# A change to a kernel

A Trainium2 kernel in raw Bass. Each change is traced through the code before it is run; then its result is given, and at the end why.

## The inputs

From the reference program:

~~~python
D_MODEL = 1024
BATCH = 1
SEQ = 256
DEPTH = 2
BRANCH_WIDTH = 512
N_BRANCHES = 3
SWA_Q_HEADS = 8
SWA_KV_HEADS = 2
SWA_GROUP = SWA_Q_HEADS // SWA_KV_HEADS
SWA_HEAD_DIM = BRANCH_WIDTH // SWA_Q_HEADS
WINDOW = 128
N_BUCKETS = 32
MAX_DISTANCE = 128
CONV_CHANNELS = BRANCH_WIDTH
CONV_WIDTH = 31
MLA_HEADS = 8
MLA_Q_RANK = 256
MLA_KV_RANK = 128
MLA_NOPE_DIM = 64
MLA_ROPE_DIM = 32
MLA_V_DIM = BRANCH_WIDTH // MLA_HEADS
ROPE_THETA = 10000.0
Q_BLOCK = 128
D_FF = 4 * D_MODEL
EPS = 1e-6
NEG_INF = -1e30
IN_SPLIT_SIZES = (
    SWA_Q_HEADS * SWA_HEAD_DIM,
    SWA_KV_HEADS * SWA_HEAD_DIM,
    SWA_KV_HEADS * SWA_HEAD_DIM,
    2 * CONV_CHANNELS,
    MLA_Q_RANK,
    MLA_KV_RANK,
    MLA_ROPE_DIM,
    N_BRANCHES * D_MODEL,
)
IN_COLS = sum(IN_SPLIT_SIZES)
IN_SPLIT_POINTS = tuple(sum(IN_SPLIT_SIZES[: i + 1]) for i in range(len(IN_SPLIT_SIZES) - 1))
DEPTH_2 = 1
GRID_W = 64
CTX_LEN = 256
H_RET = 4
RET_DK = 128
RET_DV = 128
RET_W = H_RET * RET_DV
def setup_inputs(seed=0):
    out = dict(first_inputs(seed))
    for name, value in second_inputs(seed + 1).items():
        if name != "x":
            out[name + "_2"] = value
    return out
def setup_inputs(seed=0):
    import zlib
    import numpy as np
    out = dict(_drawn_inputs(seed))
    spreads = {}
    factors = {'swa_sinks': 5.902,
     'g_q_norm': 4.025,
     'g_kv_norm': 3.303,
     'b_conv_ln': 3.579,
     'norm_mix_post_2': 4.203,
     'norm_ffn_post_2': 6.246,
     'gdn_a_log_2': 2.812,
     'ret_gn_w_2': 4.008,
     'gdn_norm_w_2': 4.677}
    for name, (base, spread) in spreads.items():
        noise = np.random.default_rng([zlib.crc32(name.encode()), seed]).standard_normal(out[name].shape)
        drawn = base * np.exp(spread * noise) if base else spread * noise
        out[name] = jnp.asarray(drawn.astype(out[name].dtype))
    for name, factor in factors.items():
        out[name] = (out[name] * factor).astype(out[name].dtype)
    return out
~~~

## The kernel

This version passes the check below. Parts that the changes do not touch are left out, as marked.

~~~python
from contextlib import ExitStack
import numpy as np
import concourse.bass as bass
import concourse.mybir as mybir
ALU = mybir.AluOpType
ACT = mybir.ActivationFunctionType
AX = mybir.AxisListType
F32 = mybir.dt.float32
I32 = mybir.dt.int32
F32R = mybir.dt.float32r
P = 128
D = 1024
T = 256
KT = D // P
# ... lines 15 to 22 left out
CHUNK = 4096
SLOTS = 4
# ... lines 25 to 29 left out
EXPERTS = 64
# ... lines 31 to 35 left out
MAIN_UNITS = HEAVY + (MIDDLE - HEAVY) // 2 + (EXPERTS - MIDDLE) // 4
SPARE_UNITS = SPARE_BLOCKS // 2
UNITS = MAIN_UNITS + SPARE_UNITS
# ... lines 39 to 52 left out
def unit_order():
    pairs = (MIDDLE - HEAVY) // 2
    groups = {"1": list(range(HEAVY)), "2": list(range(HEAVY, HEAVY + pairs)), "4": list(range(HEAVY + pairs, MAIN_UNITS)),
              "s": list(range(MAIN_UNITS, UNITS))}
    return [groups[size].pop(0) for size in UNIT_SIZES]
ORDER_OF_UNITS = unit_order()
assert sorted(ORDER_OF_UNITS) == list(range(UNITS)) and UNITS % 2 == 0
# ... lines 60 to 81 left out
CP = {}
_at = 0
for _name, _n in (("ident", 128), ("causal", 384), ("band", 384), ("thr", 32), ("rope_freq", 1), ("rope_sign", 1),
                  ("dist", 128), ("tri_f", 128), ("tri_b", 128), ("strict_f", 128), ("strict_b", 128),
                  ("level_f", 4 * 128), ("level_b", 4 * 128), ("unused", 6 * 128), ("row", 128), ("col", 4),
# ... lines 87 to 91 left out
ARENA = 28160
def tables():
# ... lines 94 to 122 left out
    put("row", np.tile(i[None, :].astype(np.float32), (P, 1)))
# ... lines 124 to 140 left out
def build(nc, stream, experts, params_once, params_layer, consts, positions, ctx_t, x_t, small, wt_rows, out):
    with ExitStack() as ctx:
# ... lines 143 to 146 left out
        ps = ctx.enter_context(nc.psum_tensor("ps", [P, 8, 512], F32))
        mem_at = -(-nc.sbuf_base // 32) * 32
        mem = sb("mem", [P, SLOTS * CHUNK + ARENA])
        arena = mem[:, SLOTS * CHUNK:]
        def placed(name, at_, dims, dt=F32R):
            return nc.alloc_sbuf_tensor_at(name, [P, *dims], dt, offset=mem_at + 4 * at_)
# ... lines 153 to 157 left out
        ones = sb("ones", [P, P])
# ... lines 159 to 182 left out
        relu = placed("relu", SLOTS * CHUNK + 22528, [2, 512], F32)
# ... lines 184 to 187 left out
        ARENA_AT = SLOTS * CHUNK
        slot_raw = [placed(f"slot_{n}", CHUNK * n, [CHUNK], F32) for n in range(SLOTS)]
        slot_lo = [placed(f"slot_{n}_rest", CHUNK * n, [CHUNK]) for n in range(SLOTS)]
        w_hi = placed("weights_rounded", ARENA_AT + 16384, [3, CHUNK // 2])
        hm_hi = placed("h_mlp_rounded", ARENA_AT + 26112, [KT, T])
        hm_lo = placed("h_mlp_rest", ARENA_AT + 23552, [KT, T])
        ff_hi = placed("ff_rounded", ARENA_AT, [FF_TILES, T])
        ff_lo = placed("ff_rest", ARENA_AT + 8192, [FF_TILES, T])
# ... lines 196 to 326 left out
        def copy_bias_tile(act, i):
            act.wait_ge(s_bf, i + 1)
            nc.scalar.copy(bias_tile(i), ps[:, 2 + i, :]).then_inc(s_bc, 1)
# ... lines 330 to 397 left out
        h2T = carve(2820, KT, T)
        gu_at = [0, CHUNK, 2 * CHUNK, SLOTS * CHUNK + 4872, SLOTS * CHUNK + 8968]
        dn_at = [SLOTS * CHUNK + 13064 + 2048 * n for n in range(5)] + [SLOTS * CHUNK + 384]
# ... lines 401 to 408 stand in the diff
        h2_lo = [nc.alloc_sbuf_tensor_at("h2_rest_0", [P, D], F32R, offset=bias_at + 8192), placed("h2_rest_1", SLOTS * CHUNK + 23304, [D])]
        pick = [nc.alloc_sbuf_tensor_at(f"pick_{n}", [P, 2, 256], F32R, offset=at_) for n, at_ in enumerate((rope_at, cst_at + 4 * CP["causal"]))]
        give = [nc.alloc_sbuf_tensor_at(f"give_{n}", [P, T], F32R, offset=at_) for n, at_ in enumerate((csil_w_at, cst_at + 4 * CP["causal"] + 2048))]
        y_hi = placed("y_rounded", SLOTS * CHUNK + 2824, [D])
        y_lo = placed("y_rest", SLOTS * CHUNK + 3848, [D])
        hid = carve(27696, 256)
        token_row = carve(2564, T)
        silu_g = carve(24328, 256)
        hidT = carve(24584, 2, 2, P)
        rw = carve(25096, 8, 2, 64)
        table = carve(26120, 2, UNITS)
        token_of = carve(26200, P)
        rank_expert = carve(26328, 64).bitcast(I32)
        spare_rows = rw[:, 7, :, :].rearrange("p a b -> p (a b)")[:, 0:3 * SPARE_BLOCKS].bitcast(I32).rearrange("p (c b) -> p c b", c=3)
        token_id = carve(26392, 2)
# ... lines 424 to 429 left out
        load_of, rank, spare_at = (work[0:EXPERTS, 608 + n:609 + n] for n in range(3))
        part = [work[0:EXPERTS, 612 + n:613 + n] for n in range(4)]
        steps = work[0:EXPERTS, 616:620]
# ... lines 433 to 438 stand in the diff
        spare_f = rw[:, 4, :, :].rearrange("p a b -> p (a b)")[:, 0:3 * SPARE_BLOCKS].rearrange("p (c b) -> p c b", c=3)
        all_parts = match.rearrange("p t j e -> p (t j e)")[:, 512:704].rearrange("p (v e) -> p v e", v=3)
        hid_shared = [hid, carve(27440, 256)]
        y_sum, y_scale = token_of[:, 0:4], token_of[:, 4:6]
        y_norm = mem[:, 3 * CHUNK:3 * CHUNK + 2048].rearrange("p (t n) -> p t n", t=2)
# ... lines 444 to 503 left out
        events = {name: sem(name) for name in (
            "squares", "modulated", "unit_squares", "heads_ready",
            "decay_ready", "ret_keys_scaled", "ret_scores", "ret_scores_decayed",
            "spread", "level_mask", "inverse", "u_copied", "rhs", "w_copied", "spread_q", "vnew", "queries", "tail", "heads_normed", "branch_inputs", "merged2",
            "tables_full", "turned", "gathered", "gate_up_done", "hidden_turned", "down_done",
            "combined", "h2_rounded", "silu_done", "gathered_copied", "hidden_copied", "y_by_scalar",
# ... lines 510 to 514 left out
            "last", "relative", "decays",
# ... lines 516 to 531 left out
        unit_entries = [[n for n, e in enumerate(ENTRIES) if e[0] == i] for i in range(UNITS)]
        for i in range(UNITS):
# ... lines 534 to 539 left out
        def in_free(eng, n):
            if n >= IN_RING:
                eng.wait_ge(E_("gate_up_done"), gate_up_count(ENTRIES[n - IN_RING][0]) if n > IN_RING else 2)
# ... lines 543 to 545 left out
        def E_(name):
            return events[name]
# ... lines 548 to 559 left out
        def over(a, shape):
            return a.broadcast_to(shape)
        def heads_col(a, n=C):
            return a.rearrange("p (h o) -> p h o", o=1).broadcast_to([P, a.shape[1], n])
        def heads_row(a, h=RH):
            return a.rearrange("p (o n) -> p o n", o=1).broadcast_to([P, h, a.shape[1]])
        def second_tensor(pe):
            pend = [SLOTS - 1]
            chunk_at = [LAYERS * LAYER_CHUNKS]
            ones_m = ones[:, :]
# ... lines 570 to 589 left out
            def x_squares(src, first):
                def part(k):
                    pe.wait_ge(E_("squares"), first + k // 2)
# ... lines 593 to 603 left out
            def turn_mod(name, first):
                room(pe, name)
                for i in range(first, first + 4):
                    pe.wait_ge(E_("mod_rows"), i + 1)
                    for f in range(4):
                        o = 2 * (4 * (i - first) + f)
                        mm = nc.tensor.matmul(bank2(name)[:, o:o + 2], mod_row(i)[:, f * P:(f + 1) * P], lane[:, 0:2], start=True, stop=True)
                    mm.then_inc(E_("mod_turned"), 1)
                done(nc.tensor.matmul(bank2(name)[:, 64:66], mod_row(first + 3)[:, 0:P], lane[:, 0:2], start=True, stop=True), name)
# ... lines 613 to 647 left out
            def unit_sums(names, src, first):
                for i, name in enumerate(names):
                    pe.wait_ge(E_("unit_squares"), first + i)
# ... lines 651 to 758 left out
            for i, (q, s) in enumerate(STEPS):
# ... lines 760 to 766 left out
                for d in range(2):
                    pe.wait_ge(E_("spread"), 4 * i + d + 1)
# ... lines 769 to 772 left out
                for d in range(2):
                    if i:
                        heads4(f"KK{q}{s}{d}", keys(d), keys(d))
                    pe.wait_ge(E_("spread"), 4 * i + d + 3)
# ... lines 777 to 850 left out
            def squares_part(first):
                def part(k):
                    pe.wait_ge(E_("squares"), first + k // 2)
# ... lines 854 to 857 left out
                spent()
            stats("mnorm", squares_part(10), KT, T)
            stats("fnorm", squares_part(14), KT, T)
# ... lines 861 to 866 stand in the diff
            GU, XG, Y, ACC = 0, 1, 2, 4
            def weights_in(n, k):
                return gu[n % IN_RING][:, :].rearrange("p (m k c) -> p k m c", m=4, k=KT)[:, k]
# ... lines 870 to 878 left out
            z.then_inc(E_("tables_full"), 1)
            for t in range(2):
                for n in range(2):
# ... lines 882 to 893 stand in the diff
                mm(ps[0:64, 3, 0:2], sel[t], ones[:, 0:2], start=(t == 0), stop=(t == 1))
            for t in range(2):
                mm(ps[:, 3, 64:128], ones_m, sel[t], start=(t == 0), stop=(t == 1))
# ... lines 897 to 903 stand in the diff
                pe.wait_ge(E_("expert_hidden_ready"), t + 1)
# ... lines 905 to 915 stand in the diff
            pe.wait_ge(E_("h2_rest"), 4)
            for t in range(2):
                for n in range(2):
                    for k in range(2):
                        z = mm(wide(ACC + 2 * t + n), hidT[:, t, k, :], weights_out(0, k, n), start=(k == 0), stop=(k == 1))
# ... lines 921 to 927 stand in the diff
            pe.wait_ge(E_("routing"), 8)
            groups = UNITS // 2
            def token_rows(g):
                pe.wait_ge(E_("gathered_copied"), 4 * g)
                for j in range(2):
                    q = ORDER_OF_UNITS[2 * g + j]
                    z = mm(ps[:, XG, j * P:(j + 1) * P], T_("ident", P)[0:UNITS, q:q + 1].broadcast_to([UNITS, P]), token_of[0:UNITS, :], start=True, stop=True)
                z.then_inc(E_("tables_full"), 1)
# ... lines 936 to 948 stand in the diff
                w = P // len(unit_entries[i])
                return slice(w * j, w * (j + 1))
            def gate_up(i):
                g, o = i // 2, (i % 2) * P
                pe.wait_ge(E_("gathered_copied"), 4 * g + 4)
# ... lines 954 to 956 left out
                for k in range(KT):
                    for j, n in enumerate(unit_entries[i]):
                        r = rows_of(i, j)
                        z = mm(wide(GU, r), xg[g % 2][:, k, o + r.start:o + r.stop], weights_in(n, k), start=(k == 0), stop=(k == KT - 1))
                        if k == KT - 1:
                            z.then_inc(E_("gate_up_done"), 1)
# ... lines 963 to 993 left out
            for i in range(UNITS):
# ... lines 995 to 1006 left out
            combine(UNITS - 1)
            for k in range(KT):
                for t in range(2):
                    if k in (0, 4):
                        pe.wait_ge(E_(("y_by_scalar", "y_by_vector")[t]), 2 * UNITS + k // 4 + 1)
# ... lines 1012 to 1018 left out
        def second_scalar(act):
# ... lines 1020 to 1028 left out
            def copy_mod(i):
# ... lines 1030 to 1032 left out
                nc.scalar.copy(mod_row(i), bank2(f"m{i}")).then_inc(E_("mod_rows"), 1)
# ... lines 1034 to 1037 left out
            A(stat2[:, 0:T], stat2[:, 0:T], ACT.Sqrt).then_inc(E_("roots"), 1)
# ... lines 1039 to 1042 left out
            A(stat2[:, T:2 * T], stat2[:, T:2 * T], ACT.Sqrt).then_inc(E_("roots"), 1)
# ... lines 1044 to 1046 left out
            A(stat2[:, 0:T], stat2[:, 0:T], ACT.Sqrt).then_inc(E_("roots"), 1)
# ... lines 1048 to 1064 left out
            for t in (2, 3):
                got(act, f"rq{t}")
                link(nc.scalar.copy(qr[:, t - 2, :, :].rearrange("p h d -> p (h d)"), bank2(f"rq{t}")))
# ... lines 1068 to 1070 left out
            def conv_input(name, dst, dims):
                got(act, name)
                nc.scalar.copy(dst, bank2(name, dims)).then_inc(E_("conv_inputs"), 1)
# ... lines 1074 to 1097 left out
            link(nc.scalar.copy(ab, ps[:, b2("gab"), 0:64].rearrange("p (t c) -> p t c", t=4)))
            read(act, "gab")
            act.sem_inc(E_("copied"), 1)
            def copy_values(t):
                got(act, f"rv{t}")
                link(nc.scalar.copy(vr[:, t, :, :].rearrange("p h d -> p (h d)"), bank2(f"rv{t}")))
# ... lines 1104 to 1108 left out
            for h in range(4):
                act.wait_ge(E_("mean_squares"), h + 4)
                A(l2[h], l2[h], ACT.Sqrt).then_inc(E_("roots"), 1)
            copy_values(0)
            copy_values(1)
            for h in range(4, 6):
                act.wait_ge(E_("mean_squares"), h + 4)
                A(l2[h], l2[h], ACT.Sqrt).then_inc(E_("roots"), 1)
# ... lines 1117 to 1126 left out
            for t in (2, 3):
                got(act, f"krT{t}")
                link(nc.scalar.copy(krT[:, :, (t - 2) * P:(t - 1) * P], bank2(f"krT{t}", 4)))
                read(act, f"krT{t}")
            for t in (2, 3):
                got(act, f"qrT{t}")
                link(nc.scalar.copy(qrT[:, :, (t - 2) * P:(t - 1) * P], bank2(f"qrT{t}", 4)))
# ... lines 1134 to 1136 left out
            for t in range(4):
                got(act, f"gkt{t}")
                link(nc.scalar.copy(gkt[:, t, :, :], bank2(f"gkt{t}", 4)))
# ... lines 1140 to 1147 left out
            def copy_turned_values(t):
                got(act, f"gvt{t}")
                link(nc.scalar.copy(gvt[:, t, :, :], bank2(f"gvt{t}", 4)))
# ... lines 1151 to 1165 left out
            def copy_early(n):
                got(act, f"early{n}")
                link(nc.scalar.copy(early_home(n), bank2(f"early{n}")[:, 0:T]))
                read(act, f"early{n}")
            for t in (2, 3):
                got(act, f"oret{t}")
                link(nc.scalar.copy(o_ret[:, t - 2, :, :], bank2(f"oret{t}", 4)))
                read(act, f"oret{t}")
            act.sem_inc(E_("copied"), 1)
            for i, (q, s) in enumerate(STEPS):
                for d in range(2):
                    g = f"{q}{s}{d}"
                    B = buf[d]
                    act.wait_ge(E_("last"), 2 * i + d + 1)
# ... lines 1180 to 1186 left out
                for n in range(1, 4):
                    for d in range(2):
                        got(act, f"U{n}_{q}{s}{d}")
                        link(nc.scalar.copy(buf[d][U], bank2(f"U{n}_{q}{s}{d}", 4)))
# ... lines 1191 to 1197 left out
                for d in range(2):
                    got(act, f"v{q}{s}{d}")
                    link(nc.scalar.copy(buf[d][MT], bank2(f"v{q}{s}{d}", 4)))
# ... lines 1201 to 1214 left out
            for n in range(2):
                act.wait_ge(E_("mean_squares"), n + 10)
                A(r8, r8, ACT.Sqrt).then_inc(E_("roots"), 1)
# ... lines 1218 to 1229 left out
            A(stat3[:, 0:T], stat3[:, 0:T], ACT.Sqrt).then_inc(E_("roots"), 1)
# ... lines 1231 to 1234 left out
            A(stat3[:, T:2 * T], stat3[:, T:2 * T], ACT.Sqrt).then_inc(E_("roots"), 1)
# ... lines 1236 to 1241 left out
        def experts_scalar(act, link):
            A = nc.scalar.activation
            act.wait_ge(E_("tables_full"), 1)
            A(rw[:, 0, :, :], ps[:, 2, 0:P].rearrange("p (t e) -> p t e", t=2), ACT.Exp, scale=-1.0).then_inc(E_("router_exp"), 1)
            for i in range(4):
                act.wait_ge(E_("turned"), i + 1)
                nc.scalar.copy(h2_hi[i // 2][:, 512 * (i % 2):512 * (i % 2) + 512], ps[:, 4 + i, :]).then_inc(E_("h2_rounded"), 1)
            for t in range(2):
                act.wait_ge(E_("gate_up_done"), t + 1)
                if t:
                    act.wait_ge(E_("expert_hidden_ready"), t)
                A(silu_g, ps[:, t, 0:256], ACT.Silu).then_inc(E_("silu_done"), 1)
            def copy_hidden(dst, bank, n):
                act.wait_ge(E_("hidden_turned"), n)
                nc.scalar.copy(dst, ps[:, bank, 0:256].rearrange("p (k s) -> p k s", k=2)).then_inc(E_("hidden_copied"), 1)
            for t in range(2):
# ... lines 1258 to 1264 stand in the diff
                g = i // 2 + 1
                act.wait_ge(E_("gate_up_done"), gate_up_count(i))
                act.wait_ge(E_("expert_hidden_ready"), i + 2)
                A(silu_g, ps[:, 0, 0:256], ACT.Silu).then_inc(E_("silu_done"), 1)
                if g < UNITS // 2:
                    copy_gathered(g, 2 * (i % 2))
                copy_hidden(hidT[:, 0, :, :], 0, i + 3)
                if g < UNITS // 2:
                    copy_gathered(g, 2 * (i % 2) + 1)
                for half in range(2):
                    act.wait_ge(E_("down_done"), down_count(i, half))
# ... lines 1276 to 1281 stand in the diff
                    z = A(xg[1].rearrange("p k s -> p (k s)")[:, 1024 * t + 512 * half:1024 * t + 512 * half + 512], ps[:, 4 + 2 * t + half, :], ACT.Square,
                          accum_out=y_sum[:, 2 * t + half:2 * t + half + 1])
            z.then_inc(E_("squares"), 1)
            act.wait_ge(E_("mean_squares"), 14)
            A(y_scale, y_scale, ACT.Sqrt).then_inc(E_("roots"), 1)
# ... lines 1287 to 1292 left out
        def sync_tail(sp):
            for s in range(SLOTS):
                sp.wait_ge(used[s], NCHUNK // SLOTS + 1)
            sp.dma_start(gu[0][:, :], experts[EXPERTS, :, 0:CHUNK]).then_inc(in_sem(0), 16)
            sp.dma_start(dn[0][:, :], experts[EXPERTS, :, CHUNK:]).then_inc(out_sem(0), 16)
            sp.wait_ge(E_("routing"), 4)
            for n, (i, kind, r) in enumerate(ENTRIES):
# ... lines 1300 to 1303 left out
                sp.dma_start(gu[n % IN_RING][:, :], experts[bass.ds(e, 1), :, 0:CHUNK].rearrange("a p n -> p (a n)")).then_inc(in_sem(n), 16)
                out_free(sp, n)
                sp.dma_start(dn[n % OUT_RING][:, :], experts[bass.ds(e, 1), :, CHUNK:].rearrange("a p n -> p (a n)")).then_inc(out_sem(n), 16)
# ... lines 1307 to 1310 left out
        def spare_loads(pool):
            rows = experts.rearrange("e p (c n) -> (e p c) n", c=3)
            last = (EXPERTS + 1) * P * 3 - 1
            def load(dst, c, r, s):
                pool.indirect_dma_start(dst, None, rows, bass.IndirectOffsetOnAxis(ap=spare_rows[:, c, r:r + 1], axis=0),
                                        bounds_check=last, oob_is_err=False).then_inc(s, 16)
# ... lines 1317 to 1325 left out
        def second_vector(dve):
            link = Step(dve, E_("vector_step_2"))
            tt, ts, stt = nc.vector.tensor_tensor, nc.vector.tensor_scalar, nc.vector.scalar_tensor_tensor
            cp, red = nc.vector.tensor_copy, nc.vector.tensor_reduce
# ... lines 1330 to 1341 left out
            def add_mod(name, first, last, scales):
                got(dve, name)
                for n in range(2):
                    z = tt(modT[:, first:last, n], bank2(name)[:, 0:2 * (last - first)].rearrange("p (f n) -> p f n", n=2)[:, :, n],
                           b_mod[:, first:last], ALU.add)
# ... lines 1347 to 1382 left out
            for t in range(2):
                cos = heads_row(C2("cos2", 64, 64 * t))
                sin = heads_row(C2("sin2", 64, 64 * t))
                for a in (kr[:, 2 + t, :, :], qr[:, t, :, :]):
# ... lines 1387 to 1391 left out
                    tt(a1, a1, s2, ALU.subtract)
                    link(tt(a2, a2, s1, ALU.add))
            dve.sem_inc(E_("heads_ready"), 1)
            ts(rowb[0], C2("row"), 1.0, None, ALU.add)
            link(ts(rowb[1], C2("row"), -1.0, float(C), ALU.mult, ALU.add))
# ... lines 1397 to 1424 left out
            dt_ = vec[:, VP["dt_bias"]:VP["dt_bias"] + 8].rearrange("p (o c) -> p o c", o=1).broadcast_to([P, 4, 8])
# ... lines 1426 to 1448 left out
            ea = ealog.rearrange("p (o c) -> p o c", o=1).broadcast_to([P, 4, 8])
# ... lines 1450 to 1455 left out
            for n, (q, s, d) in enumerate(RET_STEPS):
                if n == 4:
# ... lines 1458 to 1470 left out
                    link(cp(gcol, ps[:, b2("gcol"), 0:32].rearrange("p (t c) -> p t c", t=4)))
# ... lines 1472 to 1476 left out
                for h in range(4):
                    kvh = bank2(name)[:, h * P:(h + 1) * P]
                    if prev[d] is None:
                        z = cp(dst[:, h, :], kvh)
# ... lines 1481 to 1493 left out
            for d in range(2):
                cp(buf[d][U], heads_col(la[:, tile_of(0, 0, d), 4 * d:4 * d + 4])).then_inc(E_("spread"), 1)
# ... lines 1496 to 1500 left out
            for i, (q, s) in enumerate(STEPS):
                if i:
                    for d in range(2):
                        t = tile_of(q, s, d)
                        e = slice(4 * d, 4 * d + 4)
                        cp(buf[d][U], heads_col(la[:, t, e])).then_inc(E_("spread"), 1)
                for d in range(2):
                    t = tile_of(q, s, d)
                    e = slice(4 * d, 4 * d + 4)
                    cp(buf[d][X], heads_col(beta[:, t, e])).then_inc(E_("spread"), 1)
                    tt(be[d], beta[:, t, e], egcol[:, t, e], ALU.mult)
                for d in range(2):
# ... lines 1513 to 1520 left out
                    cp(glast[d], lastcol)
                    tt(etail[d], lastcol, gcol[:, t, e], ALU.subtract)
                    link(tt(B[PT], Gr, heads_col(gcol[:, t, e]), ALU.subtract))
                    read(dve, "Gr" + g)
                    dve.sem_inc(E_("last"), 1)
# ... lines 1526 to 1542 left out
                for d in range(2):
                    B = buf[d]
                    tt(B[XT], heads_row(T_("ident", P)), B[MT], ALU.subtract)
                for n in range(4):
                    for d in range(2):
                        B = buf[d]
                        g = f"{n}_{q}{s}{d}"
                        if n == 0:
                            got(dve, "U" + g)
                            link(tt(B[X], heads_row(T_("ident", P)), bank2("U" + g, 4), ALU.subtract))
# ... lines 1553 to 1571 left out
                    for w in range(2) if n else ():
                        for d in range(2):
                            name = f"W{w}{n}_{q}{s}{d}"
                            got(dve, name)
                            link(tt(walk[d], buf[d][XT], bank2(name, 4), ALU.subtract))
                            read(dve, name)
                            dve.sem_inc(E_("inverse"), 1)
                    for d in range(2) if n else ():
                        B = buf[d]
                        g = f"{n}_{q}{s}{d}"
                        if n < 3:
                            got(dve, "XU" + g)
                            link(tt(B[X], B[X], bank2("XU" + g, 4), ALU.subtract))
                            read(dve, "XU" + g)
                        got(dve, "UX" + g)
                        link(tt(B[XT], B[XT], bank2("UX" + g, 4), ALU.subtract))
# ... lines 1588 to 1594 left out
                if q:
                    for d in range(2):
                        t = tile_of(q, s, d)
                        got(dve, f"v{q}{s}{d}")
                        link(cp(buf[d][XT], heads_col(la[:, t, 4 * d:4 * d + 4])))
# ... lines 1600 to 1605 left out
                    for d in range(2):
# ... lines 1607 to 1609 left out
                        if s == 0:
                            link(cp(o, bank2(f"o{q}{s}{d}", 4)))
# ... lines 1612 to 1622 left out
            for n, o in enumerate((o_ret, o_gdn)):
                o3 = o.rearrange("p t h d -> p (t h) d")
                q3 = oh.rearrange("p t h d -> p (t h) d")
                col = lambda a: a.rearrange("p (g o) -> p g o", o=1).broadcast_to([P, 8, C])
                if n == 0:
                    link(red(r8b, o3, AX.X, ALU.add))
                    link(ts(r8b, r8b, 1.0 / C, None, ALU.mult))
                    link(tt(o3, o3, col(r8b), ALU.subtract))
# ... lines 1631 to 1682 left out
            sc, bi, wt = rw[:, 0, :, :], rw[:, 1, :, :], rw[:, 2, :, :]
            link(ts(sc, sc, 1.0, None, ALU.add))
            link(nc.vector.reciprocal(sc, sc))
            rb = vec[:, VP["router_bias"]:VP["router_bias"] + 64].rearrange("p (o e) -> p o e", o=1).broadcast_to([P, 2, 64])
            link(tt(bi, sc, rb, ALU.add))
            for t in range(2):
                for g in range(8):
                    z = nc.vector.max(rw[:, 3 + t, g // 8, 8 * g:8 * g + 8], bi[:, t, 8 * g:8 * g + 8])
            link(z)
            for t in range(2):
                top = rw[:, 3 + t, 0, :].rearrange("p (g r) -> p g r", r=8)
                gs, m8, keep = rw[:, 5, t, 0:8], rw[:, 5, t, 8:16], rw[:, 5, t, 16:24]
# ... lines 1695 to 1698 left out
                cand = rw[:, 6, t, :]
                link(tt(cand.rearrange("p (g r) -> p g r", r=8), bi[:, t, :].rearrange("p (g r) -> p g r", r=8),
                        keep.rearrange("p (g o) -> p g o", o=1).broadcast_to([P, 8, 8]), ALU.add))
                link(nc.vector.max(m8, cand))
                link(nc.vector.match_replace(rw[:, 7, t, :], m8, cand, -3e38))
                link(ts(bi[:, t, :], rw[:, 7, t, :], -2e38, None, ALU.is_lt))
                link(tt(wt[:, t, :], bi[:, t, :], sc[:, t, :], ALU.mult))
                ssum = rw[:, 5, t, 32:33]
                link(red(ssum, wt[:, t, :], AX.X, ALU.add))
# ... lines 1708 to 1714 stand in the diff
            row, E = C2("row"), slice(0, EXPERTS)
            ts(token_id[:, 0:1], C2("col", 1), 1.0, None, ALU.add)
            ts(token_id[:, 1:2], C2("col", 1), 129.0, None, ALU.add)
            ts(token_row[:, 0:P], row, 1.0, None, ALU.add)
            ts(token_row[:, P:T], row, 129.0, None, ALU.add)
            cp(expert_id[E, 0, :], C2("col", 1)[E].broadcast_to([EXPERTS, P]))
            link(ts(expert_id[E, 1, :], C2("col", 1)[E].broadcast_to([EXPERTS, P]), -1000.0, None, ALU.add))
            dve.wait_ge(E_("tables_full"), 2)
            cp(load_of, ps[0:EXPERTS, 3, 0:1])
            cp(loads, ps[:, 3, 64:128])
            link(cp(place, ps[:, 3, 128:256].rearrange("p (t e) -> p t e", t=2)))
            ts(scr[0], loads[E], load_of, None, ALU.is_gt)
            link(ts(scr[1], loads[E], load_of, None, ALU.is_equal))
# ... lines 1728 to 1730 left out
            ts(by_rank, row[E, 0:EXPERTS], rank, None, ALU.is_equal)
# ... lines 1732 to 1739 left out
            link(ts(steps, row[E, 0:4], float(BLOCK), cap, ALU.mult, ALU.add))
            link(ts(steps, steps, load_of, None, ALU.is_lt))
            link(red(spare_n[E, 0:1], steps, AX.X, ALU.add))
            link(cp(spare_n[E, 1:2], spare_n[E, 0:1]))
# ... lines 1744 to 1747 left out
            def hidden(dst, src, bank, weight, n):
                dve.wait_ge(E_("silu_done"), n)
                if weight is None:
                    tt(dst, src, ps[:, bank, 256:512], ALU.mult).then_inc(E_("expert_hidden_ready"), 1)
# ... lines 1752 to 1757 stand in the diff
            ts(scr[0][:, 0:SPARE_BLOCKS], row[E, 0:SPARE_BLOCKS], spare_at, None, ALU.is_ge)
            ts(by_spare, row[E, 0:SPARE_BLOCKS], part[1], None, ALU.is_lt)
            link(ts(part[2], spare_at, float(BLOCK), float(P * MAIN_UNITS), ALU.mult, ALU.add))
            link(tt(by_spare, by_spare, scr[0][:, 0:SPARE_BLOCKS], ALU.mult))
# ... lines 1762 to 1768 stand in the diff
            link(ts(spare_f[:, 0, :], ps[:, 2, 320:320 + SPARE_BLOCKS], 1000.0, float(3 * P), ALU.add, ALU.mult))
            ts(p3, C2("col", 1), 3.0, None, ALU.mult)
            link(cp(all_parts, ps[:, 2, 64:256].rearrange("p (v e) -> p v e", v=3)))
            for c in (2, 1, 0):
                z = ts(spare_f[:, c, :], spare_f[:, 0, :], p3, float(c), ALU.add, ALU.add)
# ... lines 1774 to 1779 stand in the diff
            link(tt(rw[:, 3, :, :], rw[:, 3, :, :], both(2), ALU.mult))
            link(stt(place, place, 1.0, rw[:, 3, :, :], ALU.add, ALU.add))
            link(tt(place, place, bi, ALU.mult))
# ... lines 1783 to 1785 left out
            for t in range(2):
                z = tt(match[:, t, :, :], place[:, t, :].rearrange("p (o e) -> p o e", o=1).broadcast_to([P, 8, EXPERTS]),
                       slot[:, t, :].rearrange("p (j o) -> p j o", o=1).broadcast_to([P, 8, EXPERTS]), ALU.is_equal)
            link(z)
            for t in range(2):
                z = tt(match[:, t, :, :], match[:, t, :, :], wt[:, t, :].rearrange("p (o e) -> p o e", o=1).broadcast_to([P, 8, EXPERTS]), ALU.mult)
            link(z)
            slots = slot.rearrange("p t j -> p (t j)")
# ... lines 1794 to 1812 stand in the diff
            def picks(g):
                dve.wait_ge(E_("tables_full"), 7 + g)
                for t in range(2):
                    z = ts(pick[g % 2][:, t, :], ps[:, 1, 0:256], token_id[:, t:t + 1], None, ALU.is_equal)
                z.then_inc(E_("picks_ready"), 1)
            picks(0)
            for i in range(UNITS):
                q = ORDER_OF_UNITS[i]
                if i % 2 == 0 and i // 2 + 1 < UNITS // 2:
                    picks(i // 2 + 1)
                hidden(hid, silu_g, 0, table[:, 1, q:q + 1], i + 3)
                if i >= 2:
                    dve.wait_ge(E_("combined"), i - 1)
                ts(give[i % 2][:, :], token_row, table[:, 0, q:q + 1], None, ALU.is_equal).then_inc(E_("gives_ready"), 1)
                for half in range(2):
                    dve.wait_ge(E_("y_by_scalar"), 2 * i + half + 1)
                    o = slice(512 * half, 512 * half + 512)
                    tt(y_lo[:, o], ps[:, 2 + half, :], y_hi[:, o].bitcast(F32), ALU.subtract).then_inc(E_("y_by_vector"), 1)
# ... lines 1831 to 1862 left out
        def _(pe):
            ones_m = ones[:, :]
# ... lines 1865 to 1876 left out
            for l in range(LAYERS):
# ... lines 1878 to 2056 left out
                def three(o, n, k, lo, x_hi, x_lo, start, stop, first):
                    pe.wait_ge(s_wl, at(l, 32, n + 1))
                    hi = w_hi[:, n % 3, k * P:(k + 1) * P]
                    if first:
# ... lines 2061 to 2064 left out
                    if first and n:
# ... lines 2066 to 2105 left out
        def gate_conv_var(act, l):
            act.wait_ge(s_var, at(l, 3, 3))
            nc.scalar.activation(stat[:, 0, :], stat[:, 0, :], ACT.Sqrt).then_inc(s_std, 1)
# ... lines 2109 to 2113 left out
        def _(act):
            link = Step(act, a_chain)
            for l in range(LAYERS):
# ... lines 2117 to 2127 left out
                nc.scalar.activation(stat[:, 0, :], stat[:, 0, :], ACT.Sqrt).then_inc(s_std, 1)
# ... lines 2129 to 2133 left out
                nc.scalar.copy(kv[:, :, :], pair("kv")).then_inc(free[bank_of("kv")], 1)
# ... lines 2135 to 2139 left out
                nc.scalar.copy(cqT[:, :, :], pair("cq")).then_inc(free[bank_of("cq")], 1)
                wait_full(act, "ckv", l)
                nc.scalar.activation(csq[:, 2, :], pair("ckv")[:, 0, :], ACT.Square).then_inc(s_cq, 1)
                nc.scalar.copy(ckvT[:, 0, :], pair("ckv")[:, 0, :])
                link(nc.scalar.copy(ckvT[64:96, 1, :], pair("ckv")[64:96, 1, :]))
# ... lines 2145 to 2149 left out
                for i in range(4):
                    if i == 2:
                        act.wait_ge(s_var, at(l, 3, 2))
                        nc.scalar.activation(stat[:, :, :], stat[:, :, :], ACT.Sqrt).then_inc(s_std, 1)
# ... lines 2154 to 2162 left out
                for i in range(4):
                    wait_full(act, f"qup{i}", l)
                    link(nc.scalar.copy(qcat[0:96, 2 * i:2 * i + 2, :], pair(f"qup{i}")[0:96]))
                    act.sem_inc(free[bank_of(f"qup{i}")], 1)
                    act.sem_inc(s_up, 1)
                for i in range(4):
                    wait_full(act, f"kup{i}", l)
                    link(nc.scalar.copy(kcat[0:64, 2 * i:2 * i + 2, :], pair(f"kup{i}")[0:64]))
                    act.sem_inc(free[bank_of(f"kup{i}")], 1)
                    act.sem_inc(s_up, 1)
                for t in range(2):
                    wait_full(act, f"vup{t}", l)
                    link(nc.scalar.copy(vm[:, t, :], ps[:, bank_of(f"vup{t}"), :]))
# ... lines 2176 to 2194 left out
                def copy_turned(n):
# ... lines 2196 to 2198 left out
                    nc.scalar.copy(pT[:, n % 2, :], ps[:, T_BANK + n % 2, 0:384]).then_inc(s_pt, 1)
                def copy_y(m):
                    act.wait_ge(s_pv, at(l, 16, 2 * m + 2))
                    y = m if m < 4 else 4 + m
                    nc.scalar.copy(yT[:, y, :], ps[:, Y_BANK + m % 2, 0:T]).then_inc(s_y, 1)
# ... lines 2204 to 2217 left out
                def round_half(n):
# ... lines 2219 to 2222 left out
                    nc.scalar.copy(w_hi[:, n % 3, :], slot_raw[c % SLOTS][:, (n % 2) * 2048:(n % 2) * 2048 + 2048]).then_inc(s_wh, 1)
# ... lines 2224 to 2247 left out
        def _(dve):
            link = Step(dve, v_chain)
            tt, ts, stt = nc.vector.tensor_tensor, nc.vector.tensor_scalar, nc.vector.scalar_tensor_tensor
            nc.vector.memset(ones[:, :], 1.0)
# ... lines 2252 to 2257 left out
            def bias_masks():
# ... lines 2259 to 2263 left out
                tt(delta[:, 8:256], vec[:, rel0 + 8:rel0 + 256], vec[:, rel0:rel0 + 248], ALU.subtract)
# ... lines 2265 to 2276 left out
                tt(bias_w[:, :].rearrange("p (g h) -> p g h", g=QG), own[:, :].rearrange("p (o h) -> p o h", o=1).broadcast_to([P, QG, HEADS]),
                   group[:, :].rearrange("p (g o) -> p g o", o=1).broadcast_to([P, QG, HEADS]), ALU.mult).then_inc(s_reach, 1)
                for t, m in enumerate((near, far)):
                    n = C * (t + 1)
                    tt(m, pos_f[:, 0:n].rearrange("p (o k) -> p o k", o=1).broadcast_to([P, N_BUCKETS, n]),
                       own_q[:, t, :].rearrange("p (q o) -> p q o", o=1).broadcast_to([P, N_BUCKETS, n]), ALU.is_le).then_inc(s_reach, 1)
# ... lines 2283 to 2311 left out
            for l in range(LAYERS):
# ... lines 2313 to 2451 left out
                def rest_half(n):
# ... lines 2453 to 2455 left out
                    tt(slot_lo[c % SLOTS][:, o], slot_raw[c % SLOTS][:, o], w_hi[:, n % 3, :].bitcast(F32), ALU.subtract).then_inc(s_wl, 1)
# ... lines 2457 to 2467 left out
                for i in range(16):
# ... lines 2469 to 2471 left out
                    tt(ff_lo[:, 2 * i:2 * i + 2, :], r, ff_hi[:, 2 * i:2 * i + 2, :].bitcast(F32), ALU.subtract).then_inc(s_hd, 1)
# ... lines 2473 to 2505 left out
def _features(w, first, count, width=P):
# ... lines 2507 to 2525 left out
    S = 2064
# ... lines 2527 to 2591 left out
~~~

## The check

Each version is built for the chip and then run in the instruction-level simulator with its race detector on. The run must end, and the outputs must be finite and agree with the reference within bounds. A version can fail by a data race, a semaphore race, a deadlock, NaN or inf, wrong values, a read of memory that it has not written, or a refusal by the build. The simulator fills memory that was never written with NaN and refuses most reads of bytes that still belong to an earlier tile. The race detector takes semaphore waits and drains, with what follows from them, as order. Queue order serves between TensorE's matmuls and transposes, except in the row-tile case below; on another engine it does not order a compute instruction's write after an earlier compute instruction's read, whatever the distance. It also counts as data races, when nothing orders them, two engines on one PSUM bank and 32-partition quadrant, reads included; two matmuls from different row tiles of one tiling mode into one bank and quadrant; and two Pool instructions in which different Q7 cores both read or both write the same 16 partitions, the cores being counted from each operand's start partition. A wait on an engine's compute instruction covers its earlier compute instructions. Most reads of SBUF or PSUM bytes last written under another tensor's name are refused, padding included.

## Change 1, to the kernel above

~~~diff
--- before.py
+++ after.py
@@ -401,8 +401,8 @@
         gu = [placed(f"expert_in_{n}", gu_at[n], [CHUNK], F32) for n in range(IN_RING)]
         dn = [placed(f"expert_out_{n}", dn_at[n], [2048], F32) for n in range(OUT_RING)]
         xg = [mem[:, 3 * CHUNK + 2048 * n:3 * CHUNK + 2048 * (n + 1)].rearrange("p (k s) -> p k s", k=KT) for n in range(2)]
-        own_slot = mem[:, 3 * CHUNK:3 * CHUNK + 2048].rearrange("p (j s) -> p j s", j=16)
-        in_unit = mem[:, 3 * CHUNK + 2048:3 * CHUNK + 2048 + 32 * UNITS].rearrange("p (j v q) -> p j v q", j=16, v=2)
+        own_slot = placed("own_slot", 3 * CHUNK, [16, P])
+        in_unit = placed("in_unit", 3 * CHUNK + 2048, [16, 3, UNITS])
         match = mem[:, 3 * CHUNK + 2048:3 * CHUNK + 3072].rearrange("p (t j e) -> p t j e", t=2, j=8)
         work = mem[:, 3 * CHUNK + 3400:3 * CHUNK + 4096]
         h2_hi = [nc.alloc_sbuf_tensor_at(f"h2_rounded_{t}", [P, D], F32R, offset=bias_at + 4096 * t) for t in range(2)]
@@ -433,6 +433,7 @@
         spare_n = work[:, 620:622]
         p3 = work[:, 622:623]
         weight8, unit8 = (work[:, 624 + 16 * n:640 + 16 * n] for n in range(2))
+        weight8_hi, weight8_lo = (rw[:, 6, n, 32:48] for n in range(2))
         slot = work[:, 656:672].rearrange("p (t j) -> p t j", t=2)
         slot_i, unit_i = (rw[:, 6, n, 0:16].bitcast(I32) for n in range(2))
         expert_id = rw[:, 5:7, :, :].rearrange("p v a b -> p v (a b)")
@@ -861,6 +862,8 @@
             for b in range(8):
                 pe.wait_ge(free2[b], (len(F2) - b + 7) // 8)
             experts_tensor(pe)
+        def gather_bank(g, i):
+            return 1 if g else (1, 0, 2, 3)[i]
         def experts_tensor(pe):
             mm = nc.tensor.matmul
             ones_m = ones[:, :]
@@ -882,12 +885,13 @@
                     for j in range(4):
                         z = nc.tensor.transpose(ps[:, ACC + 2 * t + n, j * P:(j + 1) * P], h2T[:, 4 * n + j, t * P:(t + 1) * P], T_("ident", P))
                     z.then_inc(E_("turned"), 1)
-            def shared_in(t):
+            def shared_in(t, first, last):
                 pe.wait_ge(in_sem(0), in_count[0])
-                for k in range(KT):
+                for k in range(first, last):
                     z = mm(wide(t), h2T[:, k, t * P:(t + 1) * P], weights_in(0, k), start=(k == 0), stop=(k == KT - 1))
-                z.then_inc(E_("gate_up_done"), 1)
-            shared_in(0)
+                if last == KT:
+                    z.then_inc(E_("gate_up_done"), 1)
+            shared_in(0, 0, KT)
             pe.wait_ge(E_("routing"), 1)
             sel = [rw[:, 1, t, :] for t in range(2)]
             for t in range(2):
@@ -897,7 +901,7 @@
             mm(ps[:, 3, 128:192], C2("strict_f"), sel[0], start=True, stop=True)
             mm(ps[:, 3, 192:256], ones_m, sel[0], start=True, stop=False)
             mm(ps[:, 3, 192:256], C2("strict_f"), sel[1], start=False, stop=True).then_inc(E_("tables_full"), 1)
-            shared_in(1)
+            shared_in(1, 0, 4)
             pe.wait_ge(E_("routing"), 2)
             mm(ps[0:64, 2, 0:2], C2("strict_f")[0:64, 0:64], spare_n[0:64, :], start=True, stop=True).then_inc(E_("tables_full"), 1)
             def shared_turn(t):
@@ -905,11 +909,13 @@
                 for k in range(2):
                     z = nc.tensor.transpose(ps[:, t, k * P:(k + 1) * P], hid_shared[t][:, k * P:(k + 1) * P], T_("ident", P))
                 z.then_inc(E_("hidden_turned"), 1)
-            shared_turn(0)
+            shared_in(1, 4, 6)
             pe.wait_ge(E_("routing"), 3)
             mm(ps[:, 2, 64:256], ones[0:64, :], own_parts, start=True, stop=True)
             mm(ps[:, 2, 256:320], expert_id[0:64, 0, :], by_rank, start=True, stop=True)
             mm(ps[:, 2, 320:320 + SPARE_BLOCKS], expert_id[0:64, 1, :], by_spare, start=True, stop=True).then_inc(E_("tables_full"), 1)
+            shared_in(1, 6, KT)
+            shared_turn(0)
             shared_turn(1)
             pe.wait_ge(out_sem(0), out_count[0])
             pe.wait_ge(E_("hidden_copied"), 2)
@@ -921,7 +927,7 @@
             z.then_inc(E_("down_done"), 1)
             pe.wait_ge(E_("routing"), 6)
             for j in range(16):
-                z = mm(ps[:, 3, 0:2 * UNITS], own_slot[:, j, :], in_unit[:, j, :, :].rearrange("p v q -> p (v q)"), start=(j == 0), stop=(j == 15))
+                z = mm(ps[:, 3, 0:3 * UNITS], own_slot[:, j, :], in_unit[:, j, :, :].rearrange("p v q -> p (v q)"), start=(j == 0), stop=(j == 15))
             z.then_inc(E_("tables_full"), 1)
             pe.wait_ge(E_("routing"), 7)
             nc.tensor.transpose(ps[0:UNITS, 2, 0:P], table[:, 0, :], T_("ident", P)).then_inc(E_("tables_full"), 1)
@@ -936,13 +942,13 @@
             def gather(g, i):
                 if i == 0:
                     pe.wait_ge(E_("picks_ready"), g + 1)
-                else:
+                elif g:
                     pe.wait_ge(E_("gathered_copied"), 4 * g + i)
                 for j in range(2):
                     k = 2 * i + j
                     for n, h2 in enumerate((h2_hi, h2_lo)):
                         for t in range(2):
-                            z = mm(ps[:, XG, 256 * j:256 * j + 256], h2[t][:, k * P:(k + 1) * P], pick[g % 2][:, t, :],
+                            z = mm(ps[:, gather_bank(g, i), 256 * j:256 * j + 256], h2[t][:, k * P:(k + 1) * P], pick[g % 2][:, t, :],
                                    start=(n == 0 and t == 0), stop=(n == 1 and t == 1))
                 z.then_inc(E_("gathered"), 1)
             def rows_of(i, j):
@@ -1258,7 +1264,7 @@
                 copy_hidden(hidT[:, t, :, :], t, t + 1)
             def copy_gathered(g, i):
                 act.wait_ge(E_("gathered"), 4 * g + i + 1)
-                nc.scalar.copy(xg[g % 2][:, 2 * i:2 * i + 2, :], ps[:, 1, :].rearrange("p (k s) -> p k s", k=2)).then_inc(E_("gathered_copied"), 1)
+                nc.scalar.copy(xg[g % 2][:, 2 * i:2 * i + 2, :], ps[:, gather_bank(g, i), :].rearrange("p (k s) -> p k s", k=2)).then_inc(E_("gathered_copied"), 1)
             for i in range(4):
                 copy_gathered(0, i)
             for i in range(UNITS):
@@ -1276,6 +1282,7 @@
                     if i:
                         act.wait_ge(E_("combined"), i)
                     nc.scalar.copy(y_hi[:, 512 * half:512 * half + 512], ps[:, 2 + half, :]).then_inc(E_("y_by_scalar"), 1)
+            A(token_of[:, 6:7], ones[:, 0:1], ACT.Sqrt)
             act.wait_ge(E_("combined"), UNITS)
             for t in range(2):
                 for half in range(2):
@@ -1708,7 +1715,7 @@
                 link(nc.vector.reciprocal(ssum, ssum))
                 link(ts(wt[:, t, :], wt[:, t, :], ssum, ROUTED_SCALE, ALU.mult, ALU.mult))
             dve.sem_inc(E_("routing"), 1)
-            for i in range(4):
+            def rest_h2(i):
                 dve.wait_ge(E_("h2_rounded"), i + 1)
                 o = slice(512 * (i % 2), 512 * (i % 2) + 512)
                 tt(h2_lo[i // 2][:, o], ps[:, 4 + i, :], h2_hi[i // 2][:, o].bitcast(F32), ALU.subtract).then_inc(E_("h2_rest"), 1)
@@ -1752,6 +1759,7 @@
                 else:
                     stt(dst, src, weight, ps[:, bank, 256:512], ALU.mult, ALU.mult).then_inc(E_("expert_hidden_ready"), 1)
             hidden(hid_shared[0], silu_g, 0, None, 1)
+            rest_h2(0)
             dve.wait_ge(E_("tables_full"), 3)
             link(cp(spare_at, ps[0:EXPERTS, 2, 0:1]))
             link(tt(part[1], spare_at, spare_n[E, 0:1], ALU.add))
@@ -1762,7 +1770,8 @@
             link(tt(part[2], part[2], part[3], ALU.subtract))
             link(ts(own_parts[:, 128:192], T_("ident", P)[E, 0:64], part[2], None, ALU.mult))
             dve.sem_inc(E_("routing"), 1)
-            hidden(hid_shared[1], silu_g, 1, None, 2)
+            rest_h2(1)
+            rest_h2(2)
             dve.wait_ge(E_("tables_full"), 4)
             link(cp(rank_expert, ps[:, 2, 256:320]))
             dve.sem_inc(E_("routing"), 1)
@@ -1774,6 +1783,8 @@
             link(z)
             link(cp(spare_rows, spare_f))
             dve.sem_inc(E_("routing"), 1)
+            hidden(hid_shared[1], silu_g, 1, None, 2)
+            rest_h2(3)
             both = lambda v: all_parts[:, v:v + 1, :].broadcast_to([P, 2, EXPERTS])
             link(tt(rw[:, 3, :, :], place, both(1), ALU.is_ge))
             tt(place, place, both(0), ALU.add)
@@ -1794,19 +1805,22 @@
             red(weight8, match.rearrange("p t j e -> p (t j) e"), AX.X, ALU.add)
             link(ts(slots, slots, -1.0, None, ALU.add))
             link(cp(slot_i, slots))
+            link(cp(weight8_hi.bitcast(F32R), weight8))
+            tt(weight8_lo, weight8, weight8_hi, ALU.subtract)
             link(ts(unit_i, slot_i, 7, None, ALU.arith_shift_right))
             link(cp(unit8, unit_i))
             link(stt(slots, unit8, -float(P), slots, ALU.mult, ALU.add))
             spread = lambda a, n: a.rearrange("p (j o) -> p j o", o=1).broadcast_to([P, 16, n])
-            tt(own_slot, row.rearrange("p (o s) -> p o s", o=1).broadcast_to([P, 16, P]), spread(slots, P), ALU.is_equal)
+            tt(own_slot[:, :, :], row.rearrange("p (o s) -> p o s", o=1).broadcast_to([P, 16, P]), spread(slots, P), ALU.is_equal)
             link(tt(in_unit[:, :, 1, :], row[:, 0:UNITS].rearrange("p (o q) -> p o q", o=1).broadcast_to([P, 16, UNITS]), spread(unit8, UNITS), ALU.is_equal))
             for t in range(2):
-                z = ts(in_unit[:, 8 * t:8 * t + 8, 0, :], in_unit[:, 8 * t:8 * t + 8, 1, :], token_id[:, t:t + 1], None, ALU.mult)
-            link(z)
-            link(tt(in_unit[:, :, 1, :], in_unit[:, :, 1, :], spread(weight8, UNITS), ALU.mult))
+                z = ts(in_unit[:, 8 * t:8 * t + 8, 0, :], in_unit[:, 8 * t:8 * t + 8, 1, :].bitcast(F32), token_id[:, t:t + 1], None, ALU.mult)
+            link(tt(in_unit[:, :, 2, :], in_unit[:, :, 1, :].bitcast(F32), spread(weight8_lo, UNITS), ALU.mult))
+            link(tt(in_unit[:, :, 1, :], in_unit[:, :, 1, :].bitcast(F32), spread(weight8_hi, UNITS), ALU.mult))
             dve.sem_inc(E_("routing"), 1)
             dve.wait_ge(E_("tables_full"), 5)
             link(cp(table, ps[:, 3, 0:2 * UNITS].rearrange("p (v q) -> p v q", v=2)))
+            link(tt(table[:, 1, :], table[:, 1, :], ps[:, 3, 2 * UNITS:3 * UNITS], ALU.add))
             dve.sem_inc(E_("routing"), 1)
             dve.wait_ge(E_("tables_full"), 6)
             cp(token_of[0:UNITS, :], ps[0:UNITS, 2, 0:P]).then_inc(E_("routing"), 1)
~~~

### Trace

1. The hunks in order.
 - `own_slot` and `in_unit` become named F32R tensors. `in_unit` gains a third plane.
 - `weight8_hi/lo` are new slices of `rw[:, 6]`.
 - `gather_bank` spreads group 0 over banks 1, 0, 2, 3.
 - `shared_in` is split by k for t=1, and `shared_turn(0)` moves behind it.
 - The table matmul widens to `3 * UNITS` columns. `gather` drops its inner wait for g=0. `copy_gathered` follows the bank.
 - ACT gets a Sqrt into `token_of[:, 6:7]`.
 - The DVE loop over `h2_lo` becomes `rest_h2(i)`, placed among other steps, and `hidden(hid_shared[1]...)` moves later.
 - The weight is split into high and low parts, and the table sum adds the third plane.

2. Space of `in_unit`. `table = carve(26120, 2, UNITS)` is followed by `token_of = carve(26200, P)`, so UNITS is at most 40, and 40 fits. `own_slot` takes 16*128 = 2048 words, slot words 0..2047. `in_unit` takes 16*3*40 = 1920 words, 2048..3967. `work` starts at 3400, so `in_unit` now covers `work[0:568]`; the old size, 1280, ended at 3328. Does it hit live data? The printed late users sit at `work` 608 and up, which is word 4008: `weight8` at 4024..4039, `unit8` at 4040..4055, `slot` at 4056..4071. They are clear.

3. The contents of `work[0:608]` are in left-out lines, probably `place`, `loads`, `scr`, `own_parts`, `by_rank` and `by_spare`. The PE reads of `own_parts`, `by_rank` and `by_spare` end with `tables_full` 4, on which DVE waits before `rank_expert`. `place` is last read for `match`, followed by `link(z)`. No printed line reads any of them after `in_unit` is written. `match`, words 2048..3071, is last read by `red(weight8, ...)`, and `link(ts(slots, ...))` covers that read before `in_unit` is written. Closed on the printed lines.

4. Name ownership. `own_slot` and `in_unit` are written under their new names and read by PE under the same names. All three planes are written: plane 1 by `is_equal`, plane 0 by two `ts` of 8 rows each, plane 2 by the low product. Later `xg` writes these bytes as `mem` before reading: four copies of two k rows fill 2048 words. `weight8` and `slots` remain `mem` bytes outside `in_unit`. Its byte size 7680 is a multiple of 32, so rounding up to 32 bytes would not reach them either.

5. The DVE chain. `weight8` is written by `red`, covered by the next link. `link(cp(weight8_hi.bitcast(F32R), weight8))` completes before `tt(weight8_lo, ...)`. That write is covered by the link on `unit_i`. Is the removed `link(z)` needed? The `ts` pair reads plane 1 and writes plane 0; the linked plane-2 `tt` follows, and its wait covers the `ts` pair too. Only then is plane 1 overwritten in place, and that write is linked before `routing` 6. Ordered.

6. `rw[:, 6, n, 32:48]` overlaps `cand` and `expert_id`. `cand` is finished long before; `expert_id` is read by the matmuls that end in `tables_full` 4, awaited. `slot_i` and `unit_i` use columns 0..15. No overlap with live bytes.

7. Values. Token ids run to 256 and the 0/1 selectors are exact in a rounded fp32 form. `weight8_hi` is already rounded, so its product with 1 keeps it; the residual is rounded again at a tiny scale. `ps[:, 3, 0:120]` fits one bank. The table takes columns 0..79, then adds 80..119 to `table[:, 1, :]`; that `tt` has one PSUM input, as the Trainium skill's PSUM page demands for VectorE, and follows a link. `routing` 7 comes after the second link.

8. The split of `shared_in(1, ...)`. The group in bank 1 starts at k=0 and stops at k=7, with spans 0..3, 4..5 and 6..7. Between them come matmuls with `start=True` in bank 2. The Trainium skill's PSUM page confines the clear of a first matmul to its own 2 KiB bank, so bank 1's partial sums survive. `gate_up_done` rises once, at `last == KT`, so its counts hold.

9. Deadlock question. PE waits for `routing` 2, then gives `tables_full` 3. DVE does `hidden` 0 (needs `gate_up_done` 1, `silu_done` 1) and `rest_h2(0)`, takes `tables_full` 3, gives `routing` 3. PE gives `tables_full` 4, finishes k=6,7, gives `gate_up_done` 2. DVE reaches `routing` 4 and 5, then `hidden` 1 waiting on `silu_done` 2. ACT's second Silu needs `gate_up_done` 2 and `expert_hidden_ready` 1, both met without DVE's later steps. `shared_turn(1)` needs 2, given by `hidden` 1. `h2_rest` 4 comes from `rest_h2(3)`, needing only ACT's early copies. No cycle.

10. Moved `rest_h2` accesses. DVE reads bank 4+i after `h2_rounded` i+1, so ACT is off that bank; PE overwrites banks 4..7 only after `h2_rest` 4. `h2_lo` is read by `gather`, later in the PE queue.

11. Gather group 0. Before `gather(0, 0)` PE has waited `routing` 8 and `picks_ready` 1.
 - Bank 1: picks are the last readers, and `picks_ready` closes it.
 - Bank 0: last reads are DVE's `hidden` 0 and ACT's copy, awaited by `hidden_copied` 2.
 - Bank 2: the `token_of` copy ends at `routing` 8.
 - Bank 3: the table reads end at `routing` 7.
 So i=1..3 need no inner wait. ACT reading bank 1 while PE writes bank 0 shares no bank. Afterwards `token_rows(1)` waits `gathered_copied` 4, and `gate_up(0)` in bank 0 waits 4*0+4 = 4; the down matmuls into banks 2 and 3 follow it. For g=1 onward, up to g=19, the bank is 1 and waits 4g+i remain.

12. The ACT Sqrt writes `token_of[:, 6:7]`, while `token_rows` reads all of `token_of[0:UNITS, :]`. The last such read precedes the last gather and `gate_up` on PE; ACT has waited for `gate_up_done` and `down_done` of unit UNITS-1 before the Sqrt. Its input `ones` is set to 1.0, and `y_sum`/`y_scale` use columns 0..5 only.

13. `sync_tail` starts loads at `routing` 4, now while `hid_shared[1]` and parts of `h2_lo` are unwritten. Ring ranges in the arena are 384..2431 and 4872..23303; `h2_lo[1]` starts at 23304, `hid_shared[1]` at 27440, `h2T` ends at 4868. None overlaps, and `gu[0]` is reused only after `gate_up_done` 2.

14. No fault was found. The riskiest access is `in_unit` growing into `work[0:568]`; the wait `dve.wait_ge(E_("tables_full"), 4)` and the links after `match` close it. The remaining doubt is the left-out layout and builder rules on F32R operands. The forecast is a pass.

Verdict before the run: it passes the check (chance of passing: 87 in 100).

### Result

The version passed the check. It also gave the right result on a Trainium2 chip.

## Why change 1 passed

A near version failed with a data race:

~~~text
RaceCondition: Single-core race (core 0)
WRITE(in_unit_75) without proper synchronization with prior op READ(in_unit_75) which is DVE instruction #1474, but this WRITE is only synchronized with DVE instructions through #1473.
Prior Instruction I-18566 : DVE TensorScalarPtr wait:S[vector_step_2]>=397 out=[dt.float32r@in_unit_75_set:[[1920, 128], [120, 8], [1, 40]]] in=[dt.float32@in_unit_75_set+40:[[1920, 128], [120, 8], [1, 40]], dt.float32@mem_set+42776:[[44544, 128], [1, 1]]] op0=AluOpType.mult reverse0=False op1=AluOpType.bypass reverse1=False apply_transpose=False is_tensor_scalar_addr=False is_scalar_tensor_tensor=False is_tensor_tensor_scan=False negate_second_output=False 
[cut]
~~~

From that version to this one:

~~~diff
--- before.py
+++ after.py
@@ -1816,5 +1816,5 @@
             for t in range(2):
                 z = ts(in_unit[:, 8 * t:8 * t + 8, 0, :], in_unit[:, 8 * t:8 * t + 8, 1, :].bitcast(F32), token_id[:, t:t + 1], None, ALU.mult)
-            tt(in_unit[:, :, 2, :], in_unit[:, :, 1, :].bitcast(F32), spread(weight8_lo, UNITS), ALU.mult)
+            link(tt(in_unit[:, :, 2, :], in_unit[:, :, 1, :].bitcast(F32), spread(weight8_lo, UNITS), ALU.mult))
             link(tt(in_unit[:, :, 1, :], in_unit[:, :, 1, :].bitcast(F32), spread(weight8_hi, UNITS), ALU.mult))
             dve.sem_inc(E_("routing"), 1)
~~~

The easiest place to break is `in_unit`'s plane 1. The two `ts(in_unit[:, 8 * t:8 * t + 8, 0, :], ...)` read it and the plane-2 `tt` reads it. The last `tt` then overwrites it in place with the product by `weight8_hi`. The change removes the `link(z)` after the `ts` pair, but `link(tt(in_unit[:, :, 2, :], ...))` replaces it. By the check's rule, a wait on an engine's compute instruction covers its earlier compute instructions, so this link orders all three reads before the overwrite.

In the near version that `tt` had no link. Its message names the read as DVE #1474, a TensorScalarPtr reading `in_unit+40` with scalar `mem+42776`. That address is 16384 + 26392, `token_id[:, 0:1]`, so the reader is the t = 0 `ts`. The write was ordered only through #1473. The write is likely the in-place plane-1 `tt`, and #1473 likely the linked `is_equal`; the message prints neither. The deciding rule is the check's: off TensorE, queue order does not put a compute instruction's write after an earlier compute instruction's read, whatever the distance.

The other moved accesses also hold: group 0's banks 1, 0, 2 and 3 are freed by `picks_ready`, `hidden_copied` 2, `routing` 8 and `routing` 7.

The trace in hindsight. The forecast was right. Step 5 decided it: it asked whether the removed `link(z)` is needed and closed it with the linked plane-2 `tt`, the very line the near version lacks. The message's row of 1920 = 16*3*40 confirms step 2's UNITS of 40. Step 14 ranked the growth of `in_unit` over `work[0:568]` as riskiest; the near run shows the plane-1 overwrite could break too. Step 3 guessed what lies in `work[0:608]`. Step 5 rests on `Step`, and steps 11 and 12 partly on PE order in left-out lines. The pass settles step 14's doubts, layout and F32R operands, for this version.

To carry over. When a link is removed between Vector reads and a later in-place Vector write of the same plane, check that some other waited Vector compute instruction, at or after the last read, or an explicit drain after it, still stands before that write.
